# A change to a kernel

A Trainium2 kernel in Tile. Each change is traced through the code before it is run; then its result is given, and at the end why.

## The inputs

From the reference program:

~~~python
D_MODEL = 2048
BATCH = 1
SEQ = 256
DEPTH = 2
HEAD_DIM = 128
N_HEADS = D_MODEL // HEAD_DIM
BRANCH_WIDTH = N_HEADS * HEAD_DIM
DSWA_PATTERNS = ((128, 1), (512, 4), (2048, 16))
N_GROUPS = 3
DSWA_QBLOCK = 128
MOBA_BLOCK = 256
MOBA_TOPK = 3
MOBA_QCHUNK = 16
N_MIXERS = 2
N_A = (DEPTH + 1) // 2
N_B = DEPTH // 2
A_IN_WIDTH = (3 * N_GROUPS + 1) * BRANCH_WIDTH
B_IN_WIDTH = 4 * BRANCH_WIDTH
EPS = 1e-6
NEG = -1e30
kernel_name = "hybrid_dilated_moba_adaln_trunk"
_drawn_inputs = setup_inputs
def setup_inputs(seed: int = 0) -> dict:
    key = jax.random.key(seed)
    ks = jax.random.split(key, 10)
    f32 = jnp.float32
    x = jax.random.normal(ks[0], (BATCH, SEQ, D_MODEL), f32)
    c = jax.random.normal(ks[1], (BATCH, D_MODEL), f32)
    norm_w = 1.0 + 0.02 * jax.random.normal(ks[2], (DEPTH, D_MODEL), f32)
    mod_w = jax.random.normal(ks[3], (DEPTH, D_MODEL, 3 * D_MODEL), f32) * (0.5 * D_MODEL ** -0.5)
    mod_b = 0.02 * jax.random.normal(ks[4], (DEPTH, 3 * D_MODEL), f32)
    a_w_in = jax.random.normal(ks[5], (N_A, D_MODEL, A_IN_WIDTH), f32) * D_MODEL ** -0.5
    a_w_out = jax.random.normal(ks[6], (N_A, BRANCH_WIDTH, D_MODEL), f32) * BRANCH_WIDTH ** -0.5
    b_w_in = jax.random.normal(ks[7], (N_B, D_MODEL, B_IN_WIDTH), f32) * D_MODEL ** -0.5
    b_w_out = jax.random.normal(ks[8], (N_B, BRANCH_WIDTH, D_MODEL), f32) * BRANCH_WIDTH ** -0.5
    final_norm_w = 1.0 + 0.02 * jax.random.normal(ks[9], (D_MODEL,), f32)
    return {"x": x, "c": c, "norm_w": norm_w, "mod_w": mod_w, "mod_b": mod_b,
            "a_w_in": a_w_in, "a_w_out": a_w_out, "b_w_in": b_w_in, "b_w_out": b_w_out,
            "final_norm_w": final_norm_w}
def setup_inputs(seed=0):
    import zlib
    import numpy as np
    out = dict(_drawn_inputs(seed))
    spreads = {}
    factors = {'norm_w': 8.0, 'mod_b': 4.903, 'final_norm_w': 2.791}
    for name, (base, spread) in spreads.items():
        noise = np.random.default_rng([zlib.crc32(name.encode()), seed]).standard_normal(out[name].shape)
        drawn = base * np.exp(spread * noise) if base else spread * noise
        out[name] = __import__('jax').numpy.asarray(drawn.astype(out[name].dtype))
    for name, factor in factors.items():
        out[name] = (out[name] * factor).astype(out[name].dtype)
    return out
~~~

## The kernel

This version passes the check below.

~~~python
import math
from contextlib import ExitStack
import numpy as np
import concourse.bass as bass
import concourse.tile as tile
from concourse import mybir
from concourse.masks import make_identity
from concourse._compat import with_exitstack
F32 = mybir.dt.float32
F32R = mybir.dt.float32r
AF = mybir.ActivationFunctionType
ALU = mybir.AluOpType
AX = mybir.AxisListType
P = 128
S = 256
D = 2048
KC = D // P
H = 16
DH = 128
EPS = 1e-6
SCALE = DH ** -0.5
GC = 512
NB = 4
SLOPES = [2.0 ** (-8.0 * (i + 1) / H) for i in range(H)]
MASKED = -1.0e33
def distance_masks():
    m = np.arange(P)
    def block(tq, tk, rule):
        d = tq[:, None] - tk[None, :]
        return np.where(rule(d), -d.astype(np.float32), np.float32(MASKED)).astype(np.float32)
    near = lambda d: (d >= 0) & (d <= 128)
    every = lambda n: (lambda d: (d >= 0) & (d % n == 0))
    even, odd, low, high = 2 * m, 2 * m + 1, m, m + P
    cols = [block(even, even, near), block(even, odd, near), block(even, even, every(4)), block(even, even, every(16)),
            block(odd, even, near), block(odd, odd, near)]
    cols += [block(q, k, lambda d: d >= 0) for q, k in ((low, low), (high, low), (high, high))]
    return np.ascontiguousarray(np.concatenate(cols, axis=1))
@with_exitstack
def trunk_kernel(ctx: ExitStack, tc: tile.TileContext, x, c, norm_w, mod_w, mod_b, a_w_in, a_w_out,
                 b_w_in, b_w_out, final_norm_w, dmask, out):
    nc = tc.nc
    pool = lambda name, bufs, **k: ctx.enter_context(tc.tile_pool(name=name, bufs=bufs, **k))
    const = pool("const", 1)
    hpool = pool("hpool", 1)
    ypool = pool("ypool", 1)
    rawp = pool("rawp", 5)
    wp = pool("wp", NB)
    tp = pool("tp", 3)
    ptp = pool("ptp", 2)
    tmpp = pool("tmpp", 1)
    maccp = pool("maccp", 2)
    small = pool("small", 4)
    actp = pool("actp", 1)
    PS = bass.MemoryType.PSUM
    ps_acc = pool("ps_acc", 4, space=PS)
    ps_s = pool("ps_s", 1, space=PS)
    ps_t = pool("ps_t", 1, space=PS)
    ps_o = pool("ps_o", 1, space=PS)
    ps_y = pool("ps_y", 1, space=PS)
    ctx.enter_context(tc.manual_schedule())
    x_v = x[0].rearrange("(m a) d -> m a d", a=2)
    x_h = x[0].rearrange("(a p) d -> p a d", a=2)
    out_h = out[0].rearrange("(a p) d -> p a d", a=2)
    xnT = [ypool.tile([P, 8, S], F32, name=f"xnT{i}", tag=f"y{i}") for i in range(2)]
    xin = [ypool.tile([P, D], F32, name=f"xin{i}", tag=f"y{2 + i}") for i in range(2)]
    rows = tp.tile([P, 512], F32, name="t")
    rows_c, rows_n, rows_b, cs = rows[:KC, 0:P], rows[:2 * KC, P:2 * P], rows[:96, 2 * P:3 * P], rows[:KC, 3 * P:]
    nc.scalar.dma_start(rows_c, c.rearrange("o (k p) -> (o k) p", p=P))
    nc.scalar.dma_start(rows_n, norm_w.rearrange("l (k p) -> (l k) p", p=P))
    nc.scalar.dma_start(rows_b, mod_b.rearrange("l (k p) -> (l k) p", p=P))
    gate = const.tile([P, D], F32, name="gate")
    dm = const.tile([P, 9 * P], F32, name="dm")
    ident = const.tile([P, P], F32, name="ident")
    make_identity(nc, ident)
    ones = const.tile([P, P], F32, name="ones")
    nc.gpsimd.memset(ones, 1.0)
    ones_r = const.tile([P, P], F32R, name="ones_r")
    nc.vector.tensor_copy(ones_r, ones)
    nhalf = const.tile([P, 2], F32, name="nhalf")
    nc.gpsimd.memset(nhalf, -0.5)
    ccT = const.tile([P, KC], F32, name="ccT")
    nwT = const.tile([P, 2 * KC], F32, name="nwT")
    mbT = const.tile([P, 96], F32, name="mbT")
    abB = const.tile([P, 2 * KC], F32, name="abB")
    ssp = const.tile([P, 8], F32, name="ssp")
    nc.scalar.activation(cs, rows_c, AF.Silu)
    pst = ps_t.tile([P, 512], F32, name="pst", tag="t")
    nc.tensor.transpose(pst[:, 0:KC], cs, ident[:KC, :KC])
    nc.vector.tensor_copy(ccT, pst[:, 0:KC])
    def start_rows():
        psn = ps_y.tile([P, 512], F32, name="psy", tag="y")
        nc.tensor.transpose(psn[:, 16:48], rows_n, ident[:32, :32])
        nc.tensor.transpose(psn[:, 48:144], rows_b, ident[:96, :96])
        nc.vector.tensor_copy(nwT, psn[:, 16:48])
        nc.vector.tensor_copy(mbT, psn[:, 48:144])
        for l in range(2):
            m1 = mbT[:, 48 * l + 16:48 * l + 32]
            nc.vector.tensor_scalar(m1, m1, 1.0, None, op0=ALU.add)
    slots = {}
    def slot(i, name, dtype=F32):
        if i < 12:
            return actp.tile([P, 1024], dtype, name=name, tag=f"a{i}")
        y = 2 + (i - 12) // 2
        if i % 2 == 0:
            slots[y] = ypool.tile([P, 2048], F32, name=f"ext{y}", tag=f"y{y}")
        return slots[y][:, (i % 2) * 1024:(i % 2 + 1) * 1024]
    def mac(acc, raw, kc, first):
        if first:
            nc.vector.tensor_scalar(acc, raw, ccT[:, kc:kc + 1], None, op0=ALU.mult)
        else:
            nc.vector.scalar_tensor_tensor(acc, raw, ccT[:, kc:kc + 1], acc, op0=ALU.mult, op1=ALU.add)
    STRIPS = [1, 2, 2, 2, 1]
    strip_acc = {}
    start_ps = ps_t.tile([P, 512], F32, name="pst", tag="t")
    start_acc = maccp.tile([P, 1024], F32, name="macc", tag="macc")
    def start_unit(u):
        part, i = 1 - u // 4, u % 4
        raw = rawp.tile([P, 4, 256], F32, name="raw", tag="raw")
        src = mod_w[0, i * 512:(i + 1) * 512, part * D:part * D + 256]
        nc.sync.dma_start(raw, src.rearrange("(c p) n -> p c n", p=P))
        for k in range(4):
            kc = 4 * i + k
            if u < 4 or 4 <= kc < 14:
                mac(start_acc[:, part * 256:(part + 1) * 256], raw[:, k], kc, (u, k) in ((0, 0), (5, 0)))
                continue
            for b in range(2):
                nc.tensor.matmul(start_ps[:, b:b + 1], raw[:, k, b * P:(b + 1) * P], ccT[:, kc:kc + 1],
                                 start=u == 4 and k == 0 and b == 0, stop=False, skip_group_check=True)
    def start_sums(ns):
        for n in ns:
            nc.tensor.matmul(start_ps[:, n:n + 1], start_acc[:, n * P:(n + 1) * P], ones[:, 0:1], start=False,
                             stop=True, skip_group_check=True)
    def strip_unit(s, u):
        w = 256 * STRIPS[s]
        n = 1024 // w
        part, i = divmod(u, KC // n)
        if u == 0:
            strip_acc[s] = maccp.tile([P, 1024], F32, name="macc", tag="macc")
        raw = rawp.tile([P, n, w], F32, name="raw", tag="raw")
        n0 = part * D + sum(STRIPS[:s]) * 256
        nc.sync.dma_start(raw, mod_w[0, i * n * P:(i + 1) * n * P, n0:n0 + w].rearrange("(c p) n -> p c n", p=P))
        for k in range(n):
            mac(strip_acc[s][:, part * w:(part + 1) * w], raw[:, k], i * n + k, i == 0 and k == 0)
    piece_acc = {}
    gate_parts = {}
    def piece_unit(layer, part, half, kc):
        key = (layer, part, half)
        if kc == 0:
            piece_acc[key] = maccp.tile([P, 1024], F32, name="macc", tag="macc")
        raw = rawp.tile([P, 1024], F32, name="raw", tag="raw")
        n0 = part * D + half * 1024
        nc.sync.dma_start(raw, mod_w[layer, kc * P:(kc + 1) * P, n0:n0 + 1024])
        mac(piece_acc[key], raw, kc, kc == 0)
    def column_sums(sums, acc, g, pool, tag):
        pc = pool.tile([P, 512], F32, name="pcs", tag=tag)
        for b in range(4):
            nc.tensor.transpose(pc[:, b * P:(b + 1) * P], acc[:, (4 * g + b) * P:(4 * g + b + 1) * P], ident)
        nc.vector.tensor_reduce(sums[:, 4 * g:4 * g + 4], pc.rearrange("p (b k) -> p b k", b=4), axis=AX.X, op=ALU.add)
    def gate_end(layer, half, n):
        acc = piece_acc[layer, 2, half][:, n * 512:(n + 1) * 512]
        hi, lo = (tp.tile([P, 512], F32R, name="t") for _ in range(2))
        nc.scalar.activation(hi, acc, AF.Copy)
        nc.vector.tensor_tensor(lo, acc, hi.bitcast(F32), op=ALU.subtract)
        gate_parts[n] = (hi, lo)
    def gate_add(half, n):
        pg = ps_y.tile([P, 512], F32, name="psy", tag="y")
        for i in range(2):
            nc.tensor.matmul(pg, ones_r, gate_parts[n][i], start=i == 0, stop=i == 1)
        g = gate[:, half * 1024 + n * 512:half * 1024 + (n + 1) * 512]
        nc.vector.tensor_tensor(g, g, pg, op=ALU.add)
    def piece_end(layer, part, half, n):
        sums = small.tile([P, 8], F32, name="sums")
        column_sums(sums, piece_acc[layer, part, half], n, ps_y, "y")
        k = half * 8 + n * 4
        dst = abB[:, part * 16 + k:part * 16 + k + 4]
        m = 48 + part * 16 + k
        nc.vector.tensor_tensor(dst, sums[:, 4 * n:4 * n + 4], mbT[:, m:m + 4], op=ALU.add)
        if part == 1:
            nc.vector.tensor_tensor(dst, dst, nwT[:, 16 + k:20 + k], op=ALU.mult)
    def add_piece(i0, i1, layer, part, half):
        for kc in range(KC):
            at(i0 + kc * (i1 - i0) // KC, piece_unit, layer, part, half, kc)
        if part == 2:
            for n in range(2):
                at(i1 + 3 + 3 * n, gate_end, layer, half, n)
                at(i1 + 5 + 3 * n, gate_add, half, n)
        else:
            for n in range(2):
                at(i1 + 4 + 2 * n, piece_end, layer, part, half, n)
    def load_gate(layer):
        row = mod_b[layer:layer + 1, 2 * D:3 * D]
        (nc.gpsimd if layer else nc.sync).dma_start(gate, row.to_broadcast([P, D]))
    def rstd_of(ss, n):
        r = small.tile([P, 2], F32, name="rstd")
        nc.gpsimd.tensor_scalar(r[:, :n], ss, 1.0 / D, EPS, op0=ALU.mult, op1=ALU.add)
        nc.gpsimd.tensor_tensor(r[:, :n], r[:, :n], nhalf[:, :n], op=ALU.pow)
        return r
    def split(dst, src):
        hi = dst[:, :, 0]
        nc.scalar.activation(hi, src, AF.Copy)
        nc.vector.tensor_tensor(dst[:, :, 1], src, hi.bitcast(F32), op=ALU.subtract)
    start_r = []
    def start_rstd(tt):
        nc.sync.dma_start(xin[tt], x_v[:, tt])
        ss = small.tile([P, 2], F32, name="ss0")
        sq = tmpp.tile([P, 1024], F32, name="sq", tag="tmp")
        for i in range(2):
            nc.scalar.activation(sq, xin[tt][:, i * 1024:(i + 1) * 1024], AF.Square, accum_out=ss[:, i:i + 1])
        st = small.tile([P, 1], F32, name="ss1")
        nc.gpsimd.tensor_tensor(st, ss[:, 0:1], ss[:, 1:2], op=ALU.add)
        start_r.append(rstd_of(st, 1))
    def start_scale(g, tt):
        xc = xin[tt][:, g * 512:(g + 1) * 512]
        if g:
            nc.vector.tensor_scalar(xc, xc, start_r[tt][:, 0:1], None, op0=ALU.mult)
        else:
            nc.scalar.activation(xc, xc, AF.Copy, scale=start_r[tt][:, 0:1])
    def start_transpose(g, tt):
        pt = (ps_s, ps_o)[tt].tile([P, 512], F32, name="pxt", tag="so"[tt])
        for b in range(4):
            k = 4 * g + b
            nc.tensor.transpose(pt[:, b * P:(b + 1) * P], xin[tt][:, k * P:(k + 1) * P], ident)
        nc.scalar.activation(xnT[g // 2][:, 4 * (g % 2):4 * (g % 2) + 4, tt * P:(tt + 1) * P],
                             pt.rearrange("p (k t) -> p k t", k=4), AF.Copy)
    hA = hpool.tile([P, KC, 2, S], F32R, name="hA", tag="h")
    def strip_end(s):
        n = 2 * STRIPS[s]
        k0 = 2 * sum(STRIPS[:s])
        if s:
            pc = small.tile([P, 8], F32, name="sums")
            for g in range(n // 2):
                column_sums(pc, strip_acc[s], g, *((ps_y, "y"), (ps_t, "t"))[g])
        else:
            pc = start_ps
        ab = small.tile([P, 8], F32, name="ab")
        nc.vector.tensor_tensor(ab[:, 4:4 + n], pc[:, n:2 * n], mbT[:, 16 + k0:16 + k0 + n], op=ALU.add)
        nc.vector.tensor_tensor(ab[:, 4:4 + n], ab[:, 4:4 + n], nwT[:, k0:k0 + n], op=ALU.mult)
        nc.vector.tensor_tensor(ab[:, 0:n], pc[:, 0:n], mbT[:, k0:k0 + n], op=ALU.add)
        hf = tmpp.tile([P, 4, S], F32, name="hf", tag="tmp")
        for b in range(n):
            k = k0 + b
            src = xnT[k // 8][:, k % 8]
            nc.scalar.activation(hA[:, k, 0], src, AF.Identity, scale=ab[:, 4 + b:5 + b], bias=ab[:, b:b + 1])
            nc.vector.tensor_scalar(hf[:, b], src, ab[:, 4 + b:5 + b], ab[:, b:b + 1], op0=ALU.mult, op1=ALU.add)
            nc.vector.tensor_tensor(hA[:, k, 1], hf[:, b], hA[:, k, 0].bitcast(F32), op=ALU.subtract)
            if s == 0 and b == 0:
                finish_converts(True)
    def moving(ps, st, kcs, w, tts, first, last):
        wh, wl = w
        for tt in tts:
            for i, kc in enumerate(kcs):
                o = ps[tt]
                hi, lo = (st(kc)[:, n, tt * P:(tt + 1) * P] for n in range(2))
                f, l = first and i == 0, last and i == len(kcs) - 1
                nc.tensor.matmul(o, hi, wh[:, i], start=f, stop=False, skip_group_check=True)
                nc.tensor.matmul(o, hi, wl[:, i], start=False, stop=False, skip_group_check=True)
                nc.tensor.matmul(o, lo, wh[:, i], start=False, stop=l, skip_group_check=True)
    def stationary(ps, st, kcs, w, first, last):
        wh, wl = w
        for h in range(4):
            o = ps[h // 2][:, h % 2 * S:(h % 2 + 1) * S]
            for i, kc in enumerate(kcs):
                f, l = first and i == 0 and h % 2 == 0, last and i == len(kcs) - 1
                hi, lo = st(kc)[:, 0, :], st(kc)[:, 1, :]
                wc = slice(h * P, (h + 1) * P)
                nc.tensor.matmul(o, wh[:, i, wc], hi, start=f, stop=False, skip_group_check=True)
                nc.tensor.matmul(o, wh[:, i, wc], lo, start=False, stop=False, skip_group_check=True)
                nc.tensor.matmul(o, wl[:, i, wc], hi, start=False, stop=l, skip_group_check=True)
    units, steps, tasks, first_tasks, conv = [], [], {}, {}, {}
    def add_unit(w, u, n0, hold=None, after=-1):
        src = w[u * 256:(u + 1) * 256, n0:n0 + GC].rearrange("(c p) n -> p c n", p=P)
        units.append({"src": src, "hold": hold, "after": after, "first": None, "last": None})
        return len(units) - 1
    def add_step(n, pe):
        i = len(steps)
        steps.append((n, pe))
        if units[n]["first"] is None:
            units[n]["first"] = i
        units[n]["last"] = i
        return i
    def at(i, f, *a):
        tasks.setdefault(i, []).append((f, a))
    def at_once(i, f, *a):
        first_tasks.setdefault(i, []).append((f, a))
    to_finish = []
    def convert(n):
        raw = rawp.tile([P, 2, GC], F32, name="raw", tag="raw")
        nc.sync.dma_start(raw, units[n]["src"])
        if units[n]["hold"] is None:
            wh = wp.tile([P, 2, GC], F32R, name="wh")
            wl = wp.tile([P, 2, GC], F32R, name="wl")
        else:
            wh, wl = (slot(i, "held", F32R).rearrange("p (c n) -> p c n", c=2) for i in units[n]["hold"])
        nc.scalar.activation(wh, raw, AF.Copy)
        to_finish.append((raw, wh, wl))
        conv[n] = (wh, wl)
    def finish_converts(halves=False):
        for raw, wh, wl in to_finish:
            for c in [slice(0, 1), slice(1, 2)] if halves else [slice(0, 2)]:
                nc.vector.tensor_tensor(wl[:, c], raw[:, c], wh[:, c].bitcast(F32), op=ALU.subtract)
        to_finish.clear()
    def plan_conversions():
        ring, held, e, plan = [], {}, -1, {}
        for n, u in enumerate(units):
            if u["hold"] is None:
                free = max(u["after"], units[ring[-NB]]["last"] if len(ring) >= NB else -1)
                ring.append(n)
            else:
                free = max(u["after"], held.get(u["hold"][0], -1))
                held[u["hold"][0]] = u["last"]
            e = max(e, free, u["first"] - 8)
            plan.setdefault(e, []).append(n)
        return plan
    groups = {}
    def group_ps(key):
        if key not in groups:
            groups[key] = [ps_acc.tile([P, GC], F32, name="acc", tag="acc") for _ in range(2)]
        return groups[key]
    act = {}
    ys = {}
    def act_of(l, j, p):
        if (l, j, p) not in act:
            act[l, j, p] = slot(slot_of(l, j, p), f"act{l}{j}{p}")
        return act[l, j, p]
    def heads_of(l, j, p):
        return act[l, j, p].rearrange("p (h t) -> p h t", h=4)
    def tokens_of(l, j, p, hh):
        return act[l, j, p].rearrange("p (a n) -> p a n", a=2)[:, :, hh * P:(hh + 1) * P]
    def y_of(l, j):
        if (l, j) not in ys:
            ys[l, j] = ypool.tile([P, 4, 2, S], F32R, name=f"y{l}{j}", tag=f"y{j}")
        return ys[l, j]
    def bias_exp(ps, dmc, slope, parts, t):
        n, w = len(parts), parts[-1].stop
        l, m, nm = (small.tile([P, 2], F32, name=i, bufs=8 if i == "l" else None) for i in ("l", "m", "nm"))
        nc.vector.scalar_tensor_tensor(t[:, :w], dmc, slope / SCALE, ps[:, :w], op0=ALU.mult, op1=ALU.add)
        for i, c in enumerate(parts):
            nc.vector.tensor_reduce(m[:, i:i + 1], t[:, c], axis=AX.X, op=ALU.max)
        nc.vector.tensor_scalar(nm[:, :n], m[:, :n], -SCALE, None, op0=ALU.mult)
        for i, c in enumerate(parts):
            nc.scalar.activation(t[:, c], t[:, c], AF.Exp, bias=nm[:, i:i + 1], scale=SCALE, accum_out=l[:, i:i + 1])
        return l
    def normalize(t, l, parts):
        n = len(parts)
        rl = small.tile([P, 2], F32, name="rl")
        nc.vector.reciprocal(rl[:, :n], l[:, :n])
        for i, c in enumerate(parts):
            nc.vector.tensor_scalar(t[:, c], t[:, c], rl[:, i:i + 1], None, op0=ALU.mult)
    def transpose_p(t, n):
        pt = ps_t.tile([P, 512], F32, name="pst", tag="t")
        for b in range(n):
            nc.tensor.transpose(pt[:, b * P:(b + 1) * P], t[:, b * P:(b + 1) * P], ident)
        pT = ptp.tile([P, 4, P], F32, name="pT")
        nc.scalar.activation(pT[:, :n], pt[:, :n * P].rearrange("p (b q) -> p b q", b=n), AF.Copy)
        return pT
    def item_a(j, hh, tt, base, offsets):
        st = {}
        head = 4 * j + hh
        tok = slice(tt * P, (tt + 1) * P)
        blocks = [(0, slice(0, S)), (1, tok), (2, tok)]
        order = blocks if tt == 0 else blocks[1:] + blocks[:1]
        parts = [slice(0, 512)]
        def s0():
            ps = ps_s.tile([P, 512], F32, name="pss", tag="s")
            n = 0
            for g, ks in order:
                w = ks.stop - ks.start
                nc.tensor.matmul(ps[:, n:n + w], heads_of("A", j, f"q{g}")[:, hh, tok],
                                 heads_of("A", j, f"k{g}")[:, hh, ks], start=True, stop=True)
                n += w
            st["t"] = tp.tile([P, 512], F32, name="t")
            st["l"] = bias_exp(ps, dm[:, 256 * tt:256 * tt + 512], SLOPES[head], parts, st["t"])
        def s1():
            normalize(st["t"], st["l"], parts)
        def s2():
            st["pT"] = transpose_p(st["t"], 4)
        def s3():
            po = ps_o.tile([P, 512], F32, name="po", tag="o")
            vs = []
            for g, ks in order:
                vs += [tokens_of("A", j, f"v{g}", hh)[:, a] for a in ((0, 1) if g == 0 else (tt,))]
            for n, vv in enumerate(vs):
                nc.tensor.matmul(po[:, 0:P], vv, st["pT"][:, n], start=n == 0, stop=n == 3)
            y = small.tile([P, S], F32, name="ysb", bufs=2)
            nc.vector.tensor_tensor(y[:, 0:P], po[:, 0:P], heads_of("A", j, "z")[:, hh, tok], op=ALU.mult)
            split(y_of("A", j)[:, hh:hh + 1, :, tt::2], y[:, None, 0:P])
        for n, f in zip(offsets, (s0, s1, s2, s3)):
            at(base + n, f)
    def item_b(j, hh, base, offsets):
        st = {}
        head = 4 * j + hh
        parts = [slice(0, P), slice(P, 3 * P)]
        def s0():
            ps = ps_s.tile([P, 512], F32, name="pss", tag="s")
            for tt, c in enumerate(parts):
                nc.tensor.matmul(ps[:, c], heads_of("B", j, "q")[:, hh, tt * P:(tt + 1) * P],
                                 heads_of("B", j, "k")[:, hh, :(tt + 1) * P], start=True, stop=True)
            st["t"] = tp.tile([P, 512], F32, name="t")
            st["l"] = bias_exp(ps, dm[:, 768:1152], SLOPES[head], parts, st["t"])
        def s1():
            normalize(st["t"], st["l"], parts)
        def s2():
            st["pT"] = transpose_p(st["t"], 3)
        def s3():
            v = tokens_of("B", j, "v", hh)
            po = ps_o.tile([P, 512], F32, name="po", tag="o")
            for tt in range(2):
                for a in range(tt + 1):
                    nc.tensor.matmul(po[:, tt * P:(tt + 1) * P], v[:, a], st["pT"][:, tt + a],
                                     start=a == 0, stop=a == tt)
            y = small.tile([P, S], F32, name="ysb", bufs=2)
            nc.vector.tensor_tensor(y, po[:, 0:S], heads_of("B", j, "z")[:, hh], op=ALU.mult)
            split(y_of("B", j)[:, hh:hh + 1], y[:, None])
        for n, f in zip(offsets, (s0, s1, s2, s3)):
            at(base + n, f)
    PARTS = ["v0", "v1", "v2", "z", "q0", "k0", "q1", "k1", "q2", "k2"]
    PARTS_B = ["v", "z", "q", "k"]
    COL = {"z": 9}
    for g in range(3):
        COL[f"q{g}"], COL[f"k{g}"], COL[f"v{g}"] = 3 * g, 3 * g + 1, 3 * g + 2
    COL_B = {"q": 0, "k": 1, "v": 2, "z": 3}
    SLOTS_A = [list(range(10)), [10, 11, 12, 13, 14, 15, 0, 1, 2, 3],
               [4, 5, 6, 7, 8, 9, 10, 11, 0, 1], [2, 3, 4, 5, 6, 7, 8, 9, 10, 11]]
    XI = [0, 1, 2, 3]
    HOLD = [(4, 5), (6, 7), (8, 9), (10, 11)]
    EARLY = 6
    def slot_of(l, j, p):
        return SLOTS_A[j][PARTS.index(p)] if l == "A" else 4 + (4 * j + PARTS_B.index(p)) % 8
    wA, wB = a_w_in[0], b_w_in[0]
    st_a = lambda kc: hA[:, kc]
    def product(p, key, st, n, u, first, last):
        def pe():
            kcs = (2 * u, 2 * u + 1)
            if p[0] != "v":
                stationary(group_ps(key), st, kcs, conv[n], first, last)
            else:
                moving(group_ps(key), st, kcs, conv[n], (0, 1), first, last)
        return add_step(n, pe)
    def evac_partial(key, s):
        _, l, j, p = key
        for n, ps in enumerate(groups[key]):
            dst = act_of(l, j, p)[:, n * GC:(n + 1) * GC]
            if s == 0:
                nc.scalar.activation(dst, ps, AF.Copy)
            else:
                nc.vector.tensor_tensor(dst, dst, ps, op=ALU.add)
    def evac(l, j, p):
        for n, ps in enumerate(groups[l, j, p]):
            dst = act_of(l, j, p)[:, n * GC:(n + 1) * GC]
            nc.scalar.activation(dst, ps, AF.Silu if p[0] == "z" else AF.Copy)
    def silu_in_place(l, j, p):
        nc.scalar.activation(act[l, j, p], act[l, j, p], AF.Silu)
    first_parts = [(0, p) for p in PARTS] + [(1, p) for p in PARTS[:EARLY]]
    u0 = 0
    for s, width in enumerate(STRIPS):
        i0 = len(steps)
        for j, p in first_parts:
            for u in range(u0, u0 + width):
                n = add_unit(wA, u, COL[p] * D + j * GC)
                i = product(p, (s, "A", j, p), st_a, n, u, u == u0, u == u0 + width - 1)
            at_once(i, evac_partial, (s, "A", j, p), s)
            if s == len(STRIPS) - 1 and p == "z":
                at(i + 1, silu_in_place, "A", j, p)
        u0 += width
        if s < len(STRIPS) - 1:
            loads = 8 * STRIPS[s + 1]
            for t in range(loads):
                at(i0 + t * (len(steps) - i0 - 5) // loads, strip_unit, s + 1, t)
            at(len(steps) - 3, strip_end, s + 1)
    first_end = len(steps)
    for i in range(6):
        at(i // 2, start_scale, 1 + i // 2, i % 2)
        at(2 * i + 1, start_transpose, 1 + i // 2, i % 2)
    for j in range(1, 4):
        i0 = len(steps)
        for i in range(8):
            base = i0 + i if j == 1 else i0 + 1 + 2 * i
            item_a(j - 1, i // 2, i % 2, base, (0, 1, 2, 4) if j == 1 else (0, 1, 3, 5))
        for n, p in enumerate(PARTS[EARLY:] if j == 1 else PARTS):
            for u in range(8):
                m = add_unit(wA, u, COL[p] * D + j * GC)
                i = product(p, ("A", j, p), st_a, m, u, u == 0, u == 7)
            at_once(i + 6 if j == 1 and n == 0 else i, evac, "A", j, p)
    at(first_end - 60, load_gate, 0)
    at(first_end - 50, lambda: nc.sync.dma_start(dm, dmask))
    pieces = [(0, 2, 0), (0, 2, 1), (1, 0, 0), (1, 0, 1), (1, 1, 0), (1, 1, 1)]
    span = (first_end + 16, len(steps) - 8)
    for n, piece in enumerate(pieces):
        add_piece(*(span[0] + (n + k) * (span[1] - span[0]) // len(pieces) for k in range(2)), *piece)
    def out_steps(l, w, epilogue, hold):
        w = w[0]
        st = lambda kc: ys[l, kc // 4][:, kc % 4]
        def step(g, u, n=None, tts=(0, 1)):
            n = add_unit(w, u, g * GC) if n is None else n
            def pe():
                moving(group_ps(("o", l, g)), st, (2 * u, 2 * u + 1), conv[n], tts, u == 0, u == 7)
            return add_step(n, pe)
        b0 = len(steps)
        for g in range(2):
            for u in range(6):
                step(g, u)
        for u in (6, 7):
            for g in range(2):
                i = step(g, u)
                if u == 7:
                    at_once(i, epilogue, g, (0, 1))
        for u in range(8):
            i = step(2, u)
        at_once(i, epilogue, 2, (0, 1))
        both = 0 if hold else 4
        for u in range(both):
            step(3, u)
        ns = {u: add_unit(w, u, 3 * GC, HOLD[u] if hold and u < 4 else None, b0 + 12 if hold else -1) for u in range(both, 8)}
        for u in range(both, 8):
            mid = step(3, u, ns[u], (0,))
        at_once(mid, epilogue, 3, (0,))
        for u in range(both, 8):
            i = step(3, u, ns[u], (1,))
        at_once(i, epilogue, 3, (1,))
        return b0, mid, i
    X = {}
    def load_x(g):
        X[g] = slot(XI[g], f"x{g}").rearrange("p (a n) -> p a n", a=2)
        nc.gpsimd.dma_start(X[g], x_h[:, :, g * GC:(g + 1) * GC])
    def epilogue(l):
        def f(g, tts):
            ps = groups["o", l, g]
            tmp = tmpp.tile([P, 2, GC], F32, name="tmp", tag="tmp")
            for tt in tts:
                nc.vector.tensor_tensor(tmp[:, tt], ps[tt], gate[:, g * GC:(g + 1) * GC], op=ALU.mult)
            for tt in tts:
                nc.vector.tensor_tensor(X[g][:, tt], X[g][:, tt], tmp[:, tt], op=ALU.add)
                nc.scalar.activation(tmp[:, tt], X[g][:, tt], AF.Square,
                                     accum_out=ssp[:, tt * 4 + g:tt * 4 + g + 1])
        return f
    def total_rstd(tt):
        st = small.tile([P, 1], F32, name="ss1")
        nc.vector.tensor_reduce(st, ssp[:, tt * 4:tt * 4 + 4], axis=AX.X, op=ALU.add)
        return rstd_of(st, 1)
    b0, mid, last = out_steps("A", a_w_out, epilogue("A"), True)
    for i in range(8):
        item_a(3, i // 2, i % 2, b0 + i, (0, 1, 2, 4))
    at(b0 - 10, load_x, 0)
    at(b0 - 10, load_x, 1)
    at(b0 + 12, load_x, 2)
    at(b0 + 12, load_x, 3)
    hB_box = []
    rB, hfB = {}, {}
    def norm_b(tt):
        r = total_rstd(tt)
        rB[tt] = small.tile([P, P], F32, name="diag", bufs=2)
        nc.scalar.activation(rB[tt], ident, AF.Copy, scale=r[:, 0:1])
    def norm_transpose(tt, g):
        if not hB_box:
            hB_box.append(hpool.tile([P, KC, 2, S], F32R, name="hB", tag="h"))
        pt = (ps_s, ps_o, ps_t, ps_y)[g].tile([P, 512], F32, name="pxt", tag="soty"[g])
        for b in range(4):
            nc.tensor.matmul(pt[:, b * P:(b + 1) * P], X[g][:, tt, b * P:(b + 1) * P], rB[tt], start=True, stop=True)
        hf = tp.tile([P, 4, P], F32, name="t")
        hs = tmpp.tile([P, 2, P], F32, name="hs", tag="tmp")
        n = 3 - g % 2
        for b in range(4):
            k = 4 * g + b
            src, a, s = pt[:, b * P:(b + 1) * P], abB[:, 16 + k:17 + k], abB[:, k:k + 1]
            if b < n:
                nc.vector.tensor_scalar(hf[:, b], src, a, s, op0=ALU.mult, op1=ALU.add)
            else:
                nc.scalar.activation(hs[:, b - n], src, AF.Identity, scale=a, bias=s)
        hfB[tt, g] = (n, hf[:, :n], hs[:, :4 - n])
    def norm_split(tt, g):
        n, hf, hs = hfB[tt, g]
        split(hB_box[0][:, 4 * g:4 * g + n, :, tt * P:(tt + 1) * P], hf)
        split(hB_box[0][:, 4 * g + n:4 * g + 4, :, tt * P:(tt + 1) * P], hs)
    for tt, i in enumerate((mid, last)):
        at_once(i, norm_b, tt)
        for g, n in enumerate((4, 6, 9, 11) if tt == 0 else (4, 5, 6, 8)):
            at_once(i + n, norm_transpose, tt, g)
            at(i + n, norm_split, tt, g)
    st_b = lambda kc: hB_box[0][:, kc]
    for j in range(4):
        i0 = len(steps)
        if j:
            for i in range(4):
                item_b(j - 1, i, i0 + 1 + 4 * i, (0, 1, 3, 5))
        for p in PARTS_B:
            col = COL_B[p] * D + j * GC
            if j == 0 and p == "v":
                ns = [add_unit(wB, u, col, HOLD[u] if u < 4 else None)
                      for u in range(8)]
                for tt in range(2):
                    for u, n in enumerate(ns):
                        def pe(n=n, u=u, tt=tt, key=("B", j, p)):
                            moving(group_ps(key), st_b, (2 * u, 2 * u + 1), conv[n], (tt,), u == 0, u == 7)
                        i = add_step(n, pe)
            else:
                for u in range(8):
                    i = product(p, ("B", j, p), st_b, add_unit(wB, u, col), u, u == 0, u == 7)
            at_once(i, evac, "B", j, p)
        if j == 0:
            at(i0, load_gate, 1)
        if j in (1, 2):
            add_piece(i0, i0 + 32, 1, 2, j - 1)
    b0, mid, last = out_steps("B", b_w_out, epilogue("B"), False)
    for i in range(4):
        item_b(3, i, b0 + 2 * i, (0, 1, 2, 4))
    fw = []
    def load_fw():
        for i in range(2):
            fw.append(slot(4 + i, f"fw{i}"))
            nc.gpsimd.dma_start(fw[i], final_norm_w[None, i * 1024:(i + 1) * 1024].to_broadcast([P, 1024]))
    at(b0, load_fw)
    def times_fw(g, tt):
        f = fw[g // 2][:, (g % 2) * GC:(g % 2 + 1) * GC]
        nc.vector.tensor_tensor(X[g][:, tt], X[g][:, tt], f, op=ALU.mult)
    def finish(tt):
        r = total_rstd(tt)
        for g in range(4):
            o = X[g][:, tt]
            if g == 3:
                f = fw[1][:, GC:]
                nc.vector.scalar_tensor_tensor(o, o, r[:, 0:1], f, op0=ALU.mult, op1=ALU.mult)
            elif g == 1:
                nc.scalar.activation(o, o, AF.Copy, scale=r[:, 0:1])
            else:
                nc.vector.tensor_scalar(o, o, r[:, 0:1], None, op0=ALU.mult)
            (nc.scalar if g % 2 else nc.sync).dma_start(out_h[:, tt, g * GC:(g + 1) * GC], o)
    for n in range(6):
        at(mid - 5 + n, times_fw, n // 2, n % 2)
    at_once(mid, finish, 0)
    at_once(last, finish, 1)
    plan = plan_conversions()
    for u in range(8):
        start_unit(u)
        if u in (1, 2):
            start_rstd(u - 1)
            start_scale(0, u - 1)
        if u == 3:
            start_transpose(0, 0)
            start_rows()
        if u == 4:
            start_transpose(0, 1)
            start_sums((2, 3))
    early = plan.pop(-1)
    convert(early[0])
    start_sums((0, 1))
    strip_end(0)
    finish_converts()
    for n in early[1:]:
        convert(n)
        finish_converts()
    for i, (n, pe) in enumerate(steps):
        pe()
        for f, a in first_tasks.get(i, []):
            f(*a)
        finish_converts()
        for m in plan.get(i, []):
            convert(m)
        for f, a in tasks.get(i, []):
            f(*a)
_INS = ["x", "c", "norm_w", "mod_w", "mod_b", "a_w_in", "a_w_out", "b_w_in", "b_w_out", "final_norm_w"]
_OUTS = [((1, S, D), "float32")]
def kernel(**inputs):
    import numpy as _np
    import concourse.bacc as _bacc
    import concourse.tile as _tile
    from concourse import mybir as _mybir
    from concourse.bass_utils import run_bass_kernel_spmd as _run
    nc = _bacc.Bacc("TRN2", target_bir_lowering=False, num_devices=1)
    arrays, args = {}, []
    given = {name: _np.ascontiguousarray(inputs[name]) for name in _INS}
    given["dmask"] = distance_masks()
    for name, a in given.items():
        arrays[f"in_{name}_dram"] = a
        args.append(nc.dram_tensor(f"in_{name}_dram", a.shape, _mybir.dt.from_np(a.dtype), kind="ExternalInput").ap())
    for i, (shape, dtype) in enumerate(_OUTS):
        dt = _mybir.dt.from_np(_np.dtype(dtype))
        args.append(nc.dram_tensor(f"out_{i}_dram", shape, dt, kind="ExternalOutput").ap())
    with _tile.TileContext(nc) as tc:
        trunk_kernel(tc, *args)
    r = _run(nc, [arrays], core_ids=[0])
    return r.results[0]["out_0_dram"]
~~~

## The check

Each version is built for the chip and then run in the instruction-level simulator with its race detector on. The run must end, and the outputs must be finite and agree with the reference within bounds. A version can fail by a data race, a semaphore race, a deadlock, NaN or inf, wrong values, a read of memory that it has not written, or a refusal by the build. The simulator fills memory that was never written with NaN and refuses most reads of bytes that still belong to an earlier tile. Tile gives a tile its slot at its first write; tiles of one tag take their slots in the order in which the code first writes them, while other ready work may be reordered; a deadlock over slots is found when the kernel is built. The race detector takes semaphore waits and drains, with what follows from them, as order. Queue order serves between TensorE's matmuls and transposes, except in the row-tile case below; on another engine it does not order a compute instruction's write after an earlier compute instruction's read, whatever the distance. It also counts as data races, when nothing orders them, two engines on one PSUM bank and 32-partition quadrant, reads included; two matmuls from different row tiles of one tiling mode into one bank and quadrant; and two Pool instructions in which different Q7 cores both read or both write the same 16 partitions, the cores being counted from each operand's start partition. A wait on an engine's compute instruction covers its earlier compute instructions. Most reads of SBUF or PSUM bytes last written under another tensor's name are refused, padding included.

## Change 1, to the kernel above

~~~diff
--- before.py
+++ after.py
@@ -266,17 +266,26 @@
                 nc.tensor.matmul(o, wh[:, i, wc], hi, start=f, stop=False, skip_group_check=True)
                 nc.tensor.matmul(o, wh[:, i, wc], lo, start=False, stop=False, skip_group_check=True)
                 nc.tensor.matmul(o, wl[:, i, wc], hi, start=False, stop=l, skip_group_check=True)
+    def stationary_head(ps, st, kcs, w, h, first, last):
+        wh, wl = w
+        wc = slice(h * P, (h + 1) * P)
+        for i, kc in enumerate(kcs):
+            both = st(kc).rearrange("p a t -> p (a t)")
+            nc.tensor.matmul(ps, wh[:, i, wc], both, start=first and i == 0, stop=False, skip_group_check=True)
+            nc.tensor.matmul(ps[:, 0:S], wl[:, i, wc], both[:, 0:S], start=False, stop=last and i == len(kcs) - 1,
+                             skip_group_check=True)
     units, steps, tasks, first_tasks, conv = [], [], {}, {}, {}
     def add_unit(w, u, n0, hold=None, after=-1):
         src = w[u * 256:(u + 1) * 256, n0:n0 + GC].rearrange("(c p) n -> p c n", p=P)
         units.append({"src": src, "hold": hold, "after": after, "first": None, "last": None})
         return len(units) - 1
-    def add_step(n, pe):
+    def add_step(ns, pe):
         i = len(steps)
-        steps.append((n, pe))
-        if units[n]["first"] is None:
-            units[n]["first"] = i
-        units[n]["last"] = i
+        steps.append((ns, pe))
+        for n in ns if isinstance(ns, tuple) else (ns,):
+            if units[n]["first"] is None:
+                units[n]["first"] = i
+            units[n]["last"] = i
         return i
     def at(i, f, *a):
         tasks.setdefault(i, []).append((f, a))
@@ -316,6 +325,9 @@
         if key not in groups:
             groups[key] = [ps_acc.tile([P, GC], F32, name="acc", tag="acc") for _ in range(2)]
         return groups[key]
+    def head_ps(key, h):
+        return groups.setdefault((key, h), None) or groups.update(
+            {(key, h): ps_acc.tile([P, GC], F32, name="acc", tag="acc")}) or groups[key, h]
     act = {}
     ys = {}
     def act_of(l, j, p):
@@ -436,6 +448,26 @@
             else:
                 moving(group_ps(key), st, kcs, conv[n], (0, 1), first, last)
         return add_step(n, pe)
+    def whole_part(l, j, p, st, w, col):
+        key = (l, j, p)
+        ns = [add_unit(w, u, col) for u in range(8)]
+        def pe(us, hs):
+            for h in hs:
+                for u in us:
+                    stationary_head(head_ps(key, h), st, (2 * u, 2 * u + 1), conv[ns[u]], h, u == 0, u == 7)
+        def evac_head(h):
+            ps = groups[key, h]
+            dst = act_of(l, j, p)[:, h * S:(h + 1) * S]
+            nc.scalar.activation(dst, ps[:, S:2 * S], AF.Copy)
+            nc.vector.tensor_tensor(dst, dst, ps[:, 0:S], op=ALU.add)
+            if p[0] == "z" and h == 3:
+                nc.scalar.activation(act[l, j, p], act[l, j, p], AF.Silu)
+        for us in ((0, 1), (2,), (3,), (4,), (5,), (6, 7)):
+            for hs in [(h,) for h in range(4)] if len(us) == 2 else [range(4)]:
+                i = add_step(tuple(ns[u] for u in us), lambda us=us, hs=hs: pe(us, hs))
+                if us[-1] == 7:
+                    at_once(i, evac_head, hs[0])
+        return i
     def evac_partial(key, s):
         _, l, j, p = key
         for n, ps in enumerate(groups[key]):
@@ -477,10 +509,13 @@
             base = i0 + i if j == 1 else i0 + 1 + 2 * i
             item_a(j - 1, i // 2, i % 2, base, (0, 1, 2, 4) if j == 1 else (0, 1, 3, 5))
         for n, p in enumerate(PARTS[EARLY:] if j == 1 else PARTS):
+            if p[0] != "v":
+                whole_part("A", j, p, st_a, wA, COL[p] * D + j * GC)
+                continue
             for u in range(8):
                 m = add_unit(wA, u, COL[p] * D + j * GC)
                 i = product(p, ("A", j, p), st_a, m, u, u == 0, u == 7)
-            at_once(i + 6 if j == 1 and n == 0 else i, evac, "A", j, p)
+            at_once(i, evac, "A", j, p)
     at(first_end - 60, load_gate, 0)
     at(first_end - 50, lambda: nc.sync.dma_start(dm, dmask))
     pieces = [(0, 2, 0), (0, 2, 1), (1, 0, 0), (1, 0, 1), (1, 1, 0), (1, 1, 1)]
@@ -592,6 +627,9 @@
                         def pe(n=n, u=u, tt=tt, key=("B", j, p)):
                             moving(group_ps(key), st_b, (2 * u, 2 * u + 1), conv[n], (tt,), u == 0, u == 7)
                         i = add_step(n, pe)
+            elif p != "v":
+                i = whole_part("B", j, p, st_b, wB, col)
+                continue
             else:
                 for u in range(8):
                     i = product(p, ("B", j, p), st_b, add_unit(wB, u, col), u, u == 0, u == 7)
~~~

### Trace

1. Inventory of the diff.
   - `stationary_head`: per head and `kc`, one 512-column matmul into a whole `ps`, then a 256-column `wl` matmul into `ps[:, 0:S]`.
   - `add_step`: accepts one unit or a tuple of units and sets each unit's `first` and `last`.
   - `head_ps`: one `acc` PSUM tile per head, kept in `groups`.
   - `whole_part`: eight units, new step grouping, `evac_head` per head into the act slots.
   - A loop, j = 1..3: non-v parts go to `whole_part`, and the `i + 6` delay on the first evacuation of j = 1 is gone.
   - B loop: z, q and k go to `whole_part` with `continue`.

2. Does the new arithmetic match the old? `st(kc)` is `hA[:, kc]` or `hB_box[0][:, kc]`, shape [128, 2, 256]. Its rearrangement is 512 contiguous float32r elements: hi in 0:256, lo in 256:512. The `wh` matmul leaves wh·hi in the left half and wh·lo in the right. The `wl` matmul adds wl·hi on the left. `evac_head` copies the right half and adds the left, giving the same three terms as `stationary`. The destination `h * S` matches the old `ps[h // 2]`, `h % 2 * S` layout copied at `n * GC`. Closed.

3. Do the accumulation flags hold? `start` is true only for u = 0, i = 0, on the first matmul into all 512 columns. Every later one adds. One output is 512 fp32, exactly 2 KiB, one bank. The right half never ends with `stop=True`, but the Trainium skill's PSUM page says last_mm has no observable effect, and the calls carry `skip_group_check`. Each head has its own tile, so no other start clears its bits. Closed.

4. Can ScalarE and VectorE collide on the bank in `evac_head`? The VectorE add reads `dst`, which the ScalarE copy wrote. Tile therefore makes it wait for that copy, and the PSUM reads do not overlap. The VectorE instruction has just one PSUM input. For z, Silu runs at h = 3, after all four adds have been issued, and depends on them through the tile. Closed.

5. PSUM slots: `ps_acc` has 4 buffers and a whole part takes 4. Heads 0..3 of the next part are first written in the same order as the earlier evacuations. Head h is evacuated at its own (6, 7) step, which precedes the next part's step 0. A v part takes two tiles, also after those evacuations. No acc tile waits on a later reader. `head_ps` creates a tile on the first call and is meant to return the stored one afterwards. Closed for slots.

6. Weight slots: `NB = 4`. With part start s, the steps are s..s+3 for units (0, 1), s+4, s+5, s+6 and s+7 for units 2..5, and s+8..s+11 for units (6, 7). Unit 6 replaces unit 2 (last s+4) and unit 7 replaces unit 3 (last s+5), both before s+8. The next part's units 0 and 1 replace units 4 and 5 (last s+6, s+7), before s+12. Next units 2 and 3 wait for s+11 and are first used at s+14 at the earliest, even for a v part. Closed.

7. Act slots at j = 1. `PARTS[EARLY:]` is q1, k1, q2, k2. `SLOTS_A[1]` is `[10, 11, 12, 13, 14, 15, 0, 1, 2, 3]`, and q1 has index 6, hence slot 0, tag `a0`. `SLOTS_A[0]` is `list(range(10))`, so `a0` holds group 0's v0. Who still reads v0?

8. The items of group 0 have base `i0 + i`, i = 0..7, offsets (0, 1, 2, 4). Each `s3` reads v0 through `tokens_of("A", j, f"v{g}", hh)` at i0+i+4. The first (i = 0) is at i0+4, the middle (i = 4) at i0+8, the last (i = 7) at i0+11. In the old code q1's eight units ended at i0+7 and the evacuation ran at i0+7+6 = i0+13, after every read.

9. When does the new q1 write `a0`? `whole_part` starts at i0. `(0, 1)` takes i0..i0+3, four singles take i0+4..i0+7, and `(6, 7)` with h = 0 is step i0+8. `at_once(i, evac_head, hs[0])` runs at i0+8, and `act_of` makes the new `a0` tile, whose first write is the ScalarE copy. In the main loop `first_tasks` run before `tasks`, so this write precedes even item 4's `s3` at i0+8. Items 5, 6 and 7 read v0 at i0+9, i0+10 and i0+11. Four readers of the old tile come after the first write of the new one.

10. Could the new write simply wait for those readers? `actp` has one buffer per tag, so the ScalarE copy needs the release of the old v0 tile, which depends on all its accessors, including item 7's PV matmuls. Those need `st["pT"]`. Item 7's `s2` runs at i0+9, and `transpose_p` fills pT with a ScalarE activation. Its `s0` at i0+7 and `s1` at i0+8 come earlier, but that pT copy is issued at i0+9, behind the evacuation copy of i0+8. The kernel uses `tc.manual_schedule()`, so ScalarE keeps the written order. ScalarE waits at the evacuation for the PV matmul, and the PV matmul waits for a later ScalarE copy. The cycle is closed.

11. Might a different tile escape it? The act dictionary keeps the old v0 object for the later items, so their reads remain accesses of the old tile. Nothing printed moves them earlier. Slots 1..3 are rewritten by k1, q2 and k2, with head 0 at i0+20, i0+32 and i0+44, after i0+11. Only q1 is affected.

12. Later groups: j = 2 items end at i0+1+14+5 = i0+20, and the first slot of group 1 reused is `a10` by q1, well after. For j = 3, slots 2..9 go first and group 2's slots 10, 11, 0, 1 are `q1, k1, q2, k2`. Its first two parts, v0 and v1, take slots 2 and 3, held by group 1's q2 and k2. v0 is evacuated at i0+7 while group 1's items ended in the j = 2 block. In B, slots alternate over two sets of four, and items of group j−1 read the other set. No second cycle there.

13. Forecast: arithmetic, PSUM banks and weight ring hold. The loss of the six-step delay puts q1's first write of `a0` three steps before v0's last read, and a one-buffer tag with fixed ScalarE order turns that into a certain slot deadlock, expected at the build.

Verdict before the run: it deadlocks (chance of passing: 4 in 100).

### Result

The version deadlocked.

~~~text
DeadlockException: Deadlock detected!
Tile raw_4771 (needed by I-4772, InstDMACopy from kernel.py::297) is waiting for a slot of tag 'raw' (without tag= or offset=, a tile's tag is its name) of pool 'rawp' (bufs=5); all of that tag's slots are held by raw_4564, raw_4686, raw_4691, raw_4743, raw_4748.
Tile actA1q1_4608 (needed by I-4609, InstActivation from kernel.py::461) is waiting for a slot of tag 'a0' of pool 'actp' (bufs=1); all of that tag's slots are held by actA0v0_287.
Tile po_4641 (needed by I-4642, InstMatmult from kernel.py::395) is waiting for a slot of tag 'o' of pool 'ps_o' (bufs=1); all of that tag's slots are held by po_4612.
If the tiles on a line above must be live at the same time, raise bufs= for their tag or give some of them another tag.
  line 716, in kernel: with _tile.TileContext(nc) as tc:
~~~

## Trying a fix

Steps 9 and 10 found it: actA1q1_4608, needed by I-4609 on ScalarE, waits for `a0`, held by actA0v0_287. po_4641 behind po_4612 and raw_4771 behind five raw tiles are followers. The repair tried here puts q1's evacuations after item 7's `s3`, yet before k1 takes the four acc slots.

~~~diff
--- before.py
+++ after.py
@@ -449,6 +449,7 @@
                 moving(group_ps(key), st, kcs, conv[n], (0, 1), first, last)
         return add_step(n, pe)
-    def whole_part(l, j, p, st, w, col):
+    def whole_part(l, j, p, st, w, col, late=False):
         key = (l, j, p)
+        end = len(steps) + 11
         ns = [add_unit(w, u, col) for u in range(8)]
         def pe(us, hs):
@@ -467,5 +468,5 @@
                 i = add_step(tuple(ns[u] for u in us), lambda us=us, hs=hs: pe(us, hs))
                 if us[-1] == 7:
-                    at_once(i, evac_head, hs[0])
+                    (at if late else at_once)(end if late else i, evac_head, hs[0])
         return i
     def evac_partial(key, s):
@@ -511,5 +512,5 @@
         for n, p in enumerate(PARTS[EARLY:] if j == 1 else PARTS):
             if p[0] != "v":
-                whole_part("A", j, p, st_a, wA, COL[p] * D + j * GC)
+                whole_part("A", j, p, st_a, wA, COL[p] * D + j * GC, j == 1 and n == 0)
                 continue
             for u in range(8):
~~~

All four q1 evacuations now run among the tasks of i0+11, registered after item 7's `s3`, so every v0 reader is issued first. They still precede k1's first matmul at i0+12, so four acc tiles suffice. The remaining risk is the stretched schedule: a gate piece now ends at first_end+56, and its two pairs of `t` tiles meet items 4 to 7 of group 1 over three buffers. Traced per engine, each wait there is released by earlier TensorE work, so a pass is likely. Chance of passing: 85 in 100.

The patched version passed the check.

The pass confirms that moving q1's four evacuations behind item 7's `s3` cures the cycle, though the patched version was not run on a chip. It gives up q1's head-by-head evacuation; the other whole parts keep it. The try called po_4641 a follower, which is false: I-4642 opens item 5's PV matmuls, which read v0, so `a0` cannot be freed before po_4641 gets its slot. Its holder po_4612 is item 4's, and the VectorE multiply that reads it is written behind the evacuation's add, which waits for I-4609. The forecast's "each wait there is released by earlier TensorE work" is false: `lo` at first_end+59 waits for item 4's transposes, written at first_end+60.

## Why change 1 failed

The deciding rule is that a tag's only slot is freed after all accessors of its tile, and an engine kept in written order cannot pass a blocked instruction to reach one that those accessors need. It rests on `actp`'s one buffer and the message's held slots. Before the change, q1's eight steps ended at i0+7 and `i + 6` put its evacuation at i0+13, after the last v0 read.

On a chip. The build stops while the instructions are being ordered, so no program exists and nothing reaches a chip.

The trace in hindsight. Steps 7 to 10 decided it, and their counts hold against the code. Step 10 took `tc.manual_schedule()` to keep ScalarE in written order, which no printed line defines; the message's held slots fit it. Its remark that item 7's `s1` at i0+8 comes earlier holds against `s2` only: `s1` is among the tasks of i0+8, so it is written behind that step's evacuation. Step 10 also did not see the link through the `o` slot, which ties item 5's matmuls to VectorE's written order. Step 5 left `head_ps` as "meant to return" the stored tile; the pass fits that reading. In the patched version its remark that head h is evacuated at its own (6, 7) step no longer holds for the first part of j = 1, whose four heads wait until i0+11, still before the next part's i0+12. Step 12 covered only the first two parts of j = 3; the third, v2, takes slot 4 from group 2's v0, which is read until i0+20 and rewritten at i0+23. The patched version passes with the arithmetic of step 2, the flags of step 3 and the weight ring of step 6 unchanged.

To carry over. When a change lengthens or regroups a product's steps or drops an evacuation delay, recompute the step of the first write into each reused slot and compare it with the last access of the tile it replaces, counting that `first_tasks` precede `tasks`. A write that is written before such an access deadlocks when that access needs, directly or through other engines and slots, work that is ordered behind the waiting write; otherwise it only waits, as `lo` does.
